# A change to a kernel

A Trainium2 kernel in raw Bass. Each change is traced through the code before it is run; then its result is given, and at the end why.

## The inputs

From the reference program:

~~~python
D_MODEL = 1024
BATCH = 1
SEQ = 256
DEPTH = 1
PLE_DIM = 256
D_CONF = D_MODEL // 2
D_SC = D_MODEL // 2
N_GROUPS_CONF = 8
N_GROUPS_SC = 8
CONF_KERNEL = 31
SC_KERNEL = 3
FFN_KERNEL = 3
D_FF = 2816
EPS = 1e-6
W_IN_COLS = 2 * D_CONF + 3 * D_SC + 2 * D_MODEL
HEAD_DIM = 64
SWA_Q_HEADS = 8
SWA_KV_HEADS = 2
SWA_GROUP = SWA_Q_HEADS // SWA_KV_HEADS
WINDOW = 128
DIFF_HEADS = 4
DIFF_V_DIM = 2 * HEAD_DIM
SWA_WIDTH = SWA_Q_HEADS * HEAD_DIM
DIFF_WIDTH = DIFF_HEADS * DIFF_V_DIM
MIX_WIDTH = SWA_WIDTH + DIFF_WIDTH
QA_COLS = SWA_Q_HEADS * HEAD_DIM
KA_COLS = SWA_KV_HEADS * HEAD_DIM
VA_COLS = SWA_KV_HEADS * HEAD_DIM
QB_COLS = DIFF_HEADS * 2 * HEAD_DIM
KB_COLS = DIFF_HEADS * 2 * HEAD_DIM
VB_COLS = DIFF_HEADS * DIFF_V_DIM
IN_COLS = QA_COLS + KA_COLS + VA_COLS + QB_COLS + KB_COLS + VB_COLS
Q_BLOCK = 128
D_FF_2 = 4 * D_MODEL
CONV_WIDTH = 3
_drawn_inputs = setup_inputs
def setup_inputs(seed=0):
    out = dict(first_inputs(seed))
    for name, value in second_inputs(seed + 1).items():
        if name != "x":
            out[name + "_2"] = value
    return out
def setup_inputs(seed=0):
    import zlib
    import numpy as np
    out = dict(_drawn_inputs(seed))
    spreads = {}
    factors = {'b_gate': 8.0,
     'ln_a_b': 4.768,
     'conv_f_b': 4.076,
     'g_ple': 5.335,
     'diff_lq1_2': 6.161,
     'diff_lk1_2': 5.218,
     'conv_b_2': 3.421,
     'diff_lq2_2': 64.0,
     'diff_lk2_2': 64.0}
    for name, (base, spread) in spreads.items():
        noise = np.random.default_rng([zlib.crc32(name.encode()), seed]).standard_normal(out[name].shape)
        drawn = base * np.exp(spread * noise) if base else spread * noise
        out[name] = __import__('jax').numpy.asarray(drawn.astype(out[name].dtype))
    for name, factor in factors.items():
        out[name] = (out[name] * factor).astype(out[name].dtype)
    return out
~~~

## The kernel

This version passes the check below. Parts that the changes do not touch are left out, as marked.

~~~python
import math
from contextlib import ExitStack
import numpy as np
import concourse.bass as bass
from concourse import mybir
P = 128
TOK = 256
D = 1024
DC = D // P
D_CONF = D_SC = 512
CK = D_CONF // P
TAPS_A, TAPS_B, TAPS_F = 31, 3, 3
# ... lines 13 to 16 left out
HALF = D // 2
HD = 64
# ... lines 19 to 33 left out
RING = 4
# ... lines 35 to 37 left out
RING_PAST = 32
# ... lines 39 to 64 left out
def make_steps():
# ... lines 66 to 68 left out
    for u, tile in enumerate(IN2_TILES):
        at = max(u, 2)
# ... lines 71 to 82 left out
    for i in range(5):
        at = 12 if i == 0 else 13 + 2 * i
# ... lines 85 to 111 left out
IN_DEFERRED = 8
# ... lines 113 to 199 left out
def build(nc, d):
    f32, f32r = mybir.dt.float32, mybir.dt.float32r
    ALU, ACT, AX = mybir.AluOpType, mybir.ActivationFunctionType, mybir.AxisListType
    ds = bass.ds
    with ExitStack() as ctx:
        sem = lambda name: ctx.enter_context(nc.semaphore(name))
        at = [(nc.sbuf_base + 31) // 32 * 32]
        def aligned(offset, size):
            step = 64 if size >= 1024 else 32
            return (offset + step - 1) // step * step
        def sb(name, shape, dt=f32, offset=None, past=0):
            size = 4 * math.prod(shape[1:])
            if offset is not None:
                return nc.alloc_sbuf_tensor_at(name, shape, dt, offset=offset)
            at[0] = aligned(at[0] - past, size) + past
            t = nc.alloc_sbuf_tensor_at(name, shape, dt, offset=at[0])
            at[0] += size
            return t
# ... lines 218 to 227 left out
        inv_ms = sb("inv_ms", [P, 2])
        rstd_in2 = sb("rstd_in2", [P, 2])
        rstd, post_rstd = sb("rstd", [P, 4]), sb("post_rstd", [P, 2])
        minus_half = sb("minus_half", [P, 8])
        o_ss = sb("o_ss", [P, 2, 2])
# ... lines 233 to 241 stand in the diff
        branch_at = aligned(at[0], 4 * DC * TOK)
        branch, o_gain = sb("branch", [P, DC, TOK]), sb("o_gain", [P, 2, D], offset=branch_at)
        h_hi = sb("h_hi", [P, DC, TOK], f32r)
        h_lo = sb("h_lo", [P, DC, TOK], f32r)
        h2_at = at[0]
        h2_hi, h2_lo = sb("h2_hi", [P, DC, TOK], f32r), sb("h2_lo", [P, DC, TOK], f32r)
        side_hi = [sb(f"side_hi{n}", [P, D], f32r, offset=h2_at + 4 * D * n) for n in range(2)]
        side_lo = [sb(f"side_lo{n}", [P, D], f32r, offset=h2_at + 4 * D * (2 + n)) for n in range(2)]
        X_tok = sb("X_tok", [P, 2, D], offset=h2_at)
        branch_tok = sb("branch_tok", [P, 2, D], offset=h2_at + 8 * D)
        src = [sb(f"src{i}", [P, TOK]) for i in range(2)]
        tmp = [sb(f"tmp{i}", [P, TOK]) for i in range(4)]
        sq_at = aligned(at[0], 4 * TOK)
        sq = [sb(f"sq{i}", [P, TOK], offset=sq_at + 4 * TOK * i) for i in range(SQ_RING)]
        at[0] = sq_at + 4 * TOK * SQ_RING
        sq_pair = [sb(f"sq_pair{i}", [P, 2 * TOK], offset=sq_at + 8 * TOK * i) for i in range(SQ_RING // 2)]
# ... lines 258 to 264 left out
        arena = at[0]
        def region(start):
            at_ = [start]
            def place(name, shape, dt=f32):
                size = 4 * math.prod(shape[1:])
                at_[0] = (at_[0] + 63) // 128 * 128 + 64 if dt == f32r else aligned(at_[0], size)
                t = sb(name, shape, dt, offset=at_[0])
# ... lines 272 to 285 left out
        p_raw = place("p_raw", [P, 2, TOK])
        lqk, lprod = place("lqk", [P, 4, HD]), place("lprod", [P, 2, HD])
        p_hi, p_lo = place("p_hi", [P, 2, TOK], f32r), place("p_lo", [P, 2, TOK], f32r)
# ... lines 289 to 303 left out
        bank = [ctx.enter_context(nc.psum_tensor(f"bank{i}", [P, 512], f32)) for i in range(8)]
# ... lines 305 to 314 left out
        def vcol(name, i):
            return vec[:, ds(COL[name] + i, 1)]
# ... lines 317 to 328 left out
        def in_tile(u):
            if u < IN_DEFERRED:
                return a_value[IN_VALUES.index(u)] if u in IN_VALUES else bank[IN_BANKS[u]][:, 0:TOK]
            return bank[slot(u)][:, 0:TOK]
        def s_tile(i):
# ... lines 334 to 341 stand in the diff
            if m < N_SWA:
                return ((0, P + 1), (PIECE, 3 * PIECE - 2))
            return ((0, P), (P, 3 * P))
        def pieces(m):
            step = PIECE if m < N_SWA else P
            return score[:, m % N_SWA, 0:3 * step].rearrange("p (n k) -> p n k", n=3)[:, :, 0:P]
        x_in = [sem(f"x_in{i}") for i in range(4)]
        g_first_in, ident_in, dist_in = sem("g_first_in"), sem("ident_in"), sem("dist_in")
        vec_in, const_in, p_in = sem("vec_in"), sem("const_in"), sem("p_in")
        raw_in = [sem(f"raw_in{i}") for i in range(RING)]
        hi_ready = sem("hi_ready")
# ... lines 353 to 359 stand in the diff
        sq_ready = sem("sq_ready")
        sum_ready = sem("sum_ready")
        pair_sum = sem("pair_sum")
        stat_ready = sem("stat_ready")
        ms_ready = sem("ms_ready")
# ... lines 365 to 419 left out
        def slot(u):
            return u % RING
        def on_side(u):
            return u - UNIT0["out2"] in OUT2_SIDE
        def hi_of(u):
            return side_hi[u - UNIT0["out2"] - OUT2_SIDE[0]] if on_side(u) else w_hi[slot(u)]
        def lo_of(u):
            return side_lo[u - UNIT0["out2"] - OUT2_SIDE[0]] if on_side(u) else w_lo[slot(u)]
# ... lines 428 to 433 left out
        def _(sp):
            def load(name, i, wait, col=0):
                s, n = wait
                if n is not None:
                    sp.wait_ge(lo_ready[s], n)
                sp.dma_start(raw[s][:, col:col + BLOCKS[name] * P],
                             d["w_" + name][ds(i, 1)].rearrange("a p n -> (a p) n")
                             ).then_inc(raw_in[s], 16)
            def load_x(n):
# ... lines 443 to 462 stand in the diff
                         .rearrange("p (c t) -> p c t", c=4)).then_inc(const_in, 16)
# ... lines 464 to 470 stand in the diff
                with sp.Fori(0, full, 1) as it:
                    for j in range(RING):
                        i = first + RING * it + j
                        load(name, i, (slot(base + first + j), it + (base + first + j) // RING),
                             first_col(base + first + j))
                for i in range(first + RING * full, units):
                    load(name, i, (slot(base + i), (base + i) // RING))
                if name == "gate":
                    sp.wait_ge(unit_done, UNIT0["gate"])
                    sp.dma_start(dist[:], d["dist"].rearrange("p (c t) -> p c t", c=2)
                                 ).then_inc(dist_in, 16)
                if name == "up2":
                    sp.wait_ge(h_lo_ready, DEFERRED0["up2"] + DC)
                    sp.wait_ge(sq_ready, SQ["up2", DC - 1])
                    sp.dma_start(post_gain[:], d["post_gain"].partition_broadcast(P)
                                 ).then_inc(post_gain_in, 16)
            for n in range(4):
                b, half = divmod(n, 2)
                sp.wait_ge(out_ready, n + 1)
                sp.dma_start(d["out"][ds(n, 1)].rearrange("a p n -> (a p) n"),
                             X_tok[:, b, o_cols(half)]).then_inc(stored, 16)
            sp.wait_ge(stored, 16 * 4)
        @block.gpsimd
        def _(pool):
            nc.gpsimd.memset(minus_half[:], -0.5).then_inc(pool_const, 1)
            pool.wait_ge(pool_const, 1)
            def rest_of_unit(u, it=0, blocks=None):
                if u < N_UNITS and on_pool(u):
                    s, n = slot(u), (blocks or unit_blocks(u)) * P
                    cols = slice(first_col(u), first_col(u) + n)
                    pool.wait_ge(hi_ready, RING * it + (u + 1))
                    nc.gpsimd.tensor_tensor(w_lo[s][:, cols], raw[s][:, cols],
                                            w_hi[s][:, cols].bitcast(f32), ALU.subtract
                                            ).then_inc(lo_ready[s], 1)
# ... lines 505 to 519 left out
            def fill_pads():
                pool.wait_ge(unit_done, UNIT0["gate"])
# ... lines 522 to 529 left out
            for u in range(1, UNIT0["b_out"] - 1):
                if u + LEAD in (5, 7, 9):
                    pool.wait_ge(lo_ready[slot(u + LEAD - 1)], (u + LEAD - 1) // RING + 1)
                rest_of_unit(u + LEAD)
                if u in (24, 26):
                    c = u // 2 - 12
                    pool.wait_ge(p_hi_ready, c + 1)
                    nc.gpsimd.tensor_tensor(p_lo[:, c, :], p_raw[:, c, :],
                                            p_hi[:, c, :].bitcast(f32), ALU.subtract
# ... lines 539 to 541 left out
            rest_of_unit(UNIT0["b_out"] - 1 + LEAD)
            rest_of_unit(UNIT0["b_out"] + LEAD)
            power("ln")
            for u in range(UNIT0["b_out"] + 1, UNIT0["o"]):
                rest_of_unit(u + LEAD)
            for c in range(DC):
                rest_of_unit(UNIT0["o"] + c + LEAD)
                add_square("up", c)
            for j in range(RING):
                rest_of_unit(UNIT0["up"] + j + LEAD)
# ... lines 552 to 600 left out
            for c in range(DC):
                if c > 0:
                    rest_of_unit(UNIT0["out2"] + c + LEAD)
# ... lines 604 to 612 left out
            for j in range(RING):
                u = UNIT0["up2"] + j + LEAD
                if j == 2:
                    pool.wait_ge(lo_ready[slot(u - 1)], (u - 1) // RING + 1)
                rest_of_unit(u)
                if j == 0:
                    power("up2")
            with pool.Fori(1, FC2 // 2, 1) as it:
                for j in range(RING):
                    rest_of_unit(UNIT0["up2"] + j + LEAD, it, 8)
            for c in range(DC):
                for r in range(4):
                    rest_of_unit(UNIT0["down2"] + 4 * c + r + LEAD)
# ... lines 626 to 630 left out
        def _(act):
            def round_unit(u, it=0, blocks=None):
                s, n = slot(u), (blocks or unit_blocks(u)) * P
                cols = slice(first_col(u), first_col(u) + n)
                act.wait_ge(raw_in[s], 16 * it + 16 * (u // RING + 1))
                if on_side(u):
                    act.wait_ge(unit_done, UNIT0["out2"])
                elif u >= RING:
                    act.wait_ge(unit_done, RING * it + (u - RING + 1))
                nc.scalar.activation(hi_of(u)[:, cols], raw[s][:, cols], ACT.Copy).then_inc(hi_ready, 1)
            def ahead(u):
                if u + LEAD < N_UNITS:
                    round_unit(u + LEAD)
            def square(name, c, source, scale=1.0):
# ... lines 645 to 651 left out
                elif (name, c) not in ADD:
                    if NORM.get(name, 0) > 0:
# ... lines 654 to 661 left out
            def gained(name, c, gain):
                nc.scalar.activation((h2_hi if name in ("in", "in2") else h_hi)[:, c, :],
                                     X[:, c, :], ACT.Copy, scale=gain).then_inc(h_hi_ready, 1)
# ... lines 665 to 668 left out
            def keep_scales(name, parts=1):
                act.wait_ge(rbc_ready, NORM[name] + 1)
                nc.scalar.activation(scales[:, 0:parts, :].rearrange("p s t -> p (s t)"),
                                     rbc_of(name)[:, 0:parts * TOK], ACT.Copy).then_inc(scales_ready, 1)
            def round_chunk(n, hi):
                act.wait_ge(src_ready, n + 1)
                nc.scalar.activation(hi, src[n % 2][:], ACT.Copy).then_inc(op_hi, 1)
            def load_table(function):
                nc.scalar.activation(unused, zeros, function)
            act.dma_start(g_first[:], d["vec"][:, COL["g_mix"]:COL["g_mix"] + DC]
                          ).then_inc(g_first_in, 16)
            act.wait_ge(memset_done, 1)
            load_table(ACT.Sigmoid)
            act.wait_ge(g_first_in, 16)
# ... lines 683 to 698 stand in the diff
                                     ACT.Square).then_inc(sq_ready, 2)
            for u in range(3):
                ahead(u)
            keep_scales("in")
            def gate_sigmoid(i):
                act.wait_ge(scaled, 2 * i + 2)
                nc.scalar.activation(ev[i][:], in_tile(2 * i + 1), ACT.Sigmoid).then_inc(sig_ready, 1)
            def round_in(c):
                round_chunk(CHUNK0["h_in"] + c, h_hi[:, c, :])
# ... lines 708 to 719 left out
            ahead(7)
            round_in(6)
            round_in(7)
            gate_sigmoid(2)
            gate_sigmoid(3)
# ... lines 725 to 735 stand in the diff
                    if r == 0 and i > 0:
                        round_s(i - 1)
                    if r == 0:
                        act.wait_ge(unit_done, u + 1)
                        act.wait_ge(pad_ready, i + 1)
                        nc.scalar.activation(ev[i][:], in_tile(u), ACT.Copy
                                             ).then_inc(sig_ready, 1)
            act.wait_ge(vec_in, 16)
            for n in range(2 * DC):
# ... lines 745 to 752 left out
                act.wait_ge(unit_done, u + 1)
                g, c, b = (gate_b, n, DC + n) if n < DC else (gate_a, n - DC, n - DC)
                nc.scalar.activation(g[:, c, :], in_tile(u), ACT.Sigmoid,
                                     bias=vcol("b_gate", b)).then_inc(gates_ready, 1)
            def keep_embedding(i):
                act.wait_ge(unit_done, UNIT0["ple"] + i + 1)
                nc.scalar.activation(branch[:, 2 * i:2 * i + 2, :].rearrange("p c t -> p (c t)"),
                                     bank[slot(TILE0["ple"] + i)][:], ACT.Copy
# ... lines 761 to 784 left out
            for i in range(4):
# ... lines 786 to 788 left out
                nc.scalar.activation(h2_hi[:, 2 * i:2 * i + 2, :].rearrange("p c t -> p (c t)"),
                                     bank[slot(TILE0["a_out"] + i)][:], ACT.Copy).then_inc(op_hi, 2)
# ... lines 791 to 793 left out
            def round_hidden(n0, j, q):
                act.wait_ge(src_ready, j + (SRC_BEFORE[n0] + 1))
                nc.scalar.activation(f_hi[:, ds(j, 1), :], src[q][:], ACT.Copy).then_inc(op_hi, 1)
# ... lines 797 to 799 left out
            def keep_x(b):
                act.wait_ge(xT_done, b + 1)
                for half in range(2):
                    nc.scalar.activation(X_tok[:, b, o_cols(half)], xT_ps[b][half][:], ACT.Copy
                                         ).then_inc(xT_kept, 1)
            def keep_branch_tok(b, half):
                act.wait_ge(branchT_done, b + 1)
                nc.scalar.activation(branch_tok[:, b, o_cols(half)], branch_ps[b][half][:], ACT.Copy,
                                     scale=post_rstd[:, b:b + 1]).then_inc(branchT_kept, 1)
            def feed_forward(name, it, value_conv, w, b, first=False, last_blocks=None, turn=0):
                base, n0 = UNIT0[name], FF_CHUNK0[name]
                per_pair = 2 if value_conv else 1
                for n in range(RING):
                    q, r = divmod(n, 2)
                    j = 2 * it + q
                    if not (first and n in (1, 2)):
                        round_unit(base + n + LEAD, it, last_blocks if n >= RING - LEAD else 8)
# ... lines 817 to 876 left out
            def copy_v(i):
# ... lines 878 to 880 left out
                nc.scalar.activation(to, bank[slot(IN2_TILE["v_T", i])][:, 0:TOK].rearrange(
                    "p (b n) -> p b n", b=2), ACT.Copy).then_inc(v_ready, 1)
# ... lines 883 to 905 left out
            def round_y(c):
                act.wait_ge(yT_done, (c // 2 * 2 + 2) if c < 4 else c + 1)
                nc.scalar.activation(y_hi[:, c, :], y_tile(c), ACT.Copy, scale=y_gain(c)).then_inc(op_hi, 1)
# ... lines 909 to 915 left out
            def scale_first(m):
                act.wait_ge(den_done, DEN[m])
                for b, (lo, hi) in enumerate(block_cols(m)):
                    nc.scalar.activation(score[:, m % N_SWA, lo:hi], score[:, m % N_SWA, lo:hi],
                                         ACT.Copy, scale=rden[:, m, b:b + 1]).then_inc(first_scaled, 1)
# ... lines 921 to 956 left out
            def keep_branch(name, norm, c, unit, gain):
                act.wait_ge(unit_done, unit + 1)
# ... lines 959 to 981 left out
            def o_squares(half, b):
                if b == 0:
                    act.wait_ge(half_done, half + 1)
                else:
                    act.wait_ge(unit_done, UNIT0["down2"] + 16 * (half + 1))
# ... lines 987 to 990 left out
            for r in range(32):
                ahead(UNIT0["down2"] + r)
# ... lines 993 to 1001 left out
        def _(dve):
            def rest_of_unit(u, it=0, blocks=None):
                if on_pool(u):
                    return
                s, n = slot(u), (blocks or unit_blocks(u)) * P
                cols = slice(first_col(u), first_col(u) + n)
                dve.wait_ge(hi_ready, RING * it + (u + 1))
                nc.vector.tensor_tensor(lo_of(u)[:, cols], raw[s][:, cols],
                                        hi_of(u)[:, cols].bitcast(f32), ALU.subtract
                                        ).then_inc(lo_ready[s], 1)
            def ahead(u):
                if u + LEAD < N_UNITS:
                    rest_of_unit(u + LEAD)
            def gained_rest(name, c, gain):
                hi, lo = (h2_hi, h2_lo) if name in ("in", "in2") else (h_hi, h_lo)
                dve.wait_ge(h_hi_ready, DEFERRED0[name] + c + 1)
                nc.vector.scalar_tensor_tensor(lo[:, c, :], X[:, c, :], gain,
                                               hi[:, c, :].bitcast(f32), ALU.mult, ALU.subtract
# ... lines 1020 to 1044 left out
            def scale_in(u):
                dve.wait_ge(unit_done, u + 1)
                if u == 0:
                    dve.wait_ge(scales_ready, SCALES["in"])
                nc.vector.tensor_tensor(in_tile(u), in_tile(u), scales[:, 0, :], ALU.mult
                                        ).then_inc(scaled, 1)
            def scale_tile(name, n, t, u, it=0, turn=0):
                dve.wait_ge(unit_done, RING * it + (u + 1))
# ... lines 1053 to 1059 left out
            def rest_of_chunk(n, hi, lo):
                dve.wait_ge(op_hi, n + 1)
                nc.vector.tensor_tensor(lo, src[n % 2][:], hi.bitcast(f32), ALU.subtract
                                        ).then_inc(op_lo, 1)
            nc.vector.memset(zeros, 0.0).then_inc(memset_done, 1)
            nc.vector.memset(ones_over[:, 0:P], 1.0 / D_CONF).then_inc(memset_done, 1)
            nc.vector.memset(ones_over[:, P:P + 1], 1.0 / D).then_inc(memset_done, 1)
# ... lines 1067 to 1086 stand in the diff
                    dve.wait_ge(sum_ready, ADD["in", 2 * n - 2])
                both = sumsq[:].rearrange("p s t -> p (s t)")
                nc.vector.tensor_tensor(both, sq_pair[n - 1][:], both, ALU.add).then_inc(sum_ready, 2)
            def conv_steps(first, last):
                for n in range(first, min(last, 2 * TAPS_A)):
# ... lines 1092 to 1113 left out
            def in_sources(first):
                for c in (first, first + 1):
                    n = CHUNK0["h_in"] + c
# ... lines 1117 to 1120 left out
            def in_rests(first):
                for c in (first, first + 1):
                    rest_of_chunk(CHUNK0["h_in"] + c, h_hi[:, c, :], h_lo[:, c, :])
            def pad_a(i):
                dve.wait_ge(sig_ready, i + 1)
                nc.vector.tensor_tensor(a_value[i], in_tile(2 * i), ev[i][:], ALU.mult
# ... lines 1127 to 1142 left out
            dve.wait_ge(src_ready, CHUNK0["h_in"] + DC)
# ... lines 1144 to 1152 left out
            def rest_s(i):
                dve.wait_ge(op_hi, CHUNK0["s"] + i + 1)
                nc.vector.tensor_tensor(s_lo[:, i, :], s_tile(i), s_hi[:, i, :].bitcast(f32),
                                        ALU.subtract).then_inc(op_lo, 1)
            for i in range(CK):
                for r in range(3):
                    u = 8 + 3 * i + r
                    ahead(u)
                    if r == 1:
                        dve.wait_ge(sig_ready, CK + i + 1)
                        dve.wait_ge(unit_done, u + 1)
                        nc.vector.tensor_tensor(cv_pad[:, i, TAPS_B - 1:], in_tile(u),
                                                ev[i][:], ALU.mult).then_inc(pad_ready, 1)
                    if r == 2:
                        dve.wait_ge(sconv_step, 3 * i + 3)
                        dve.wait_ge(unit_done, u + 1)
# ... lines 1169 to 1190 left out
            def gate_branch(i):
                dve.wait_ge(unit_done, UNIT0["b_out"] + i + 1)
# ... lines 1193 to 1198 left out
            for c in range(CK):
                nc.vector.tensor_tensor(conv[:, c, :], conv[:, c, :], rbc[:, 0:TOK],
                                        ALU.subtract).then_inc(ln_step, 1)
# ... lines 1202 to 1257 left out
            def gated(i):
                dve.wait_ge(unit_done, UNIT0["a_out"] + i + 1)
# ... lines 1260 to 1397 left out
            def copy_out(tile, unit):
                kind, i = tile
                source = bank[slot(IN2_TILE[tile])]
                dve.wait_ge(unit_done, UNIT0["in2"] + unit + 1)
# ... lines 1402 to 1583 left out
        def _(pe):
# ... lines 1585 to 1588 left out
            def unit_here(u, it=0):
                pe.wait_ge(lo_ready[slot(u)], it + (u // RING + 1))
            def products(ps, s, block0, ks, hi, lo, start, stop, ready=None, w=None):
                w_of = w or (w_hi[s], w_lo[s])
                for n, k in enumerate(ks):
                    if ready is not None:
                        pe.wait_ge(*ready(k))
                    b = block0 + n
                    wh, wl = (part[:, b * P:(b + 1) * P] for part in w_of)
                    nc.tensor.matmul(ps, wh, hi[:, k, :], start=start and n == 0, stop=False)
                    nc.tensor.matmul(ps, wh, lo[:, k, :], start=False, stop=False)
                    last = nc.tensor.matmul(ps, wl, hi[:, k, :], start=False,
                                            stop=stop and n == len(ks) - 1)
                return last
            def lagging(tiles, ks, hi, lo, hi_here, lo_here, start, stop):
                for k in list(ks) + [None]:
# ... lines 1605 to 1610 left out
                    if k != ks[0]:
                        behind = ks[-1] if k is None else k - 1
                        pe.wait_ge(*lo_here(behind))
                        for ps, s in tiles:
                            last = nc.tensor.matmul(ps, w_hi[s][:, behind * P:(behind + 1) * P],
                                                    lo[:, behind, :], start=False,
                                                    stop=stop and k is None)
                            if stop and k is None:
                                last.then_inc(unit_done, 1)
# ... lines 1620 to 1623 left out
            def chunk_ready(name):
                return lambda k: (op_lo, CHUNK0[name] + k + 1)
            def deferred_ready(name):
                return lambda k: (h_lo_ready, DEFERRED0[name] + k + 1)
            def mean_squares(name):
# ... lines 1629 to 1642 left out
                for n in range(len(parts)):
                    for b in range(2):
                        for k, part in enumerate(sums):
                            if part is last_sq and b == 0:
                                pe.wait_ge(sq_ready, SQ[parts[n], chunks - 1])
                            last = nc.tensor.matmul(stat_of(name)[:, 2 * n + b:2 * n + b + 1],
                                                    part[:, n, b * P:(b + 1) * P], col,
                                                    start=k == 0, stop=k == len(sums) - 1)
                last.then_inc(stat_ready, 1)
            def broadcast_rsqrt(name):
# ... lines 1653 to 1655 left out
                for n, values in enumerate(sources):
                    for b in range(2):
                        last = nc.tensor.transpose(
                            rbc_of(name)[:, (2 * n + b) * P:(2 * n + b + 1) * P],
                            values[:, b:b + 1].broadcast_to([P, P]), ident[:])
                last.then_inc(rbc_ready, 1)
            def plain_units(name, count, hi, lo, ready=None, norm=None, start=0):
                for i in range(start, count):
                    u, t = UNIT0[name] + i, TILE0[name] + i
                    unit_here(u)
                    bank_free(t)
                    products(bank[slot(t)][:, 0:TOK], slot(u), 0, range(DC), hi, lo, True, True,
                             ready if i == 0 else None).then_inc(unit_done, 1)
# ... lines 1669 to 1672 left out
            def first_pair(name, hi, lo, rounded, ready, norm=None, late=2):
                u, t = UNIT0[name], TILE0[name]
                tiles = [(bank[slot(t + n)][:, 0:TOK], slot(u + n)) for n in range(2)]
                for n, (ps, s) in enumerate(tiles):
                    unit_here(u + n)
                    bank_free(t + n)
                    products(ps, s, 0, range(DC - late), hi, lo, True, False,
                             ready if n == 0 else None)
                lagging(tiles, range(DC - late, DC), hi, lo, rounded, ready, False, True)
# ... lines 1682 to 1689 left out
            def rounded_first(u):
                ps = in_tile(u)
                for k in range(DC):
                    wh = w_hi[slot(u)][:, k * P:(k + 1) * P]
                    nc.tensor.matmul(ps, wh, h2_hi[:, k, :], start=k == 0, stop=False)
                    nc.tensor.matmul(ps, wh, h2_lo[:, k, :], start=False, stop=False)
                unit_here(u)
                for k in range(DC):
# ... lines 1698 to 1729 stand in the diff
                        pe.wait_ge(ident_in, 16)
                        broadcast_rsqrt("in")
                products(in_tile(u), slot(u), first, range(first, DC), hi, lo,
                         first == 0, True, ready).then_inc(unit_done, 1)
            with pe.Fori(0, 2, 1) as it:
                for n in range(RING):
                    unit_here(24 + n, it)
                    bank_free(24 + n, it, RING)
                    products(bank[slot(24 + n)][:, 0:TOK], slot(24 + n), 0, range(DC), h_hi, h_lo,
                             True, True).then_inc(unit_done, 1)
            for u in range(IN_STATIC, UNIT0["b_out"]):
                unit_here(u)
                bank_free(u)
                products(bank[slot(u)][:, 0:TOK], slot(u), 0, range(DC), h_hi, h_lo, True, True
                         ).then_inc(unit_done, 1)
                if u == LN_MEAN:
                    for c in range(CK):
                        if c == 0:
                            pe.wait_ge(conv_step, 4 * TAPS_A)
                        last = nc.tensor.matmul(rbc[:, 0:TOK], ones_over[:, 0:P], conv[:, c, :],
                                                start=c == 0, stop=c == CK - 1)
                    last.then_inc(mean_ready, 1)
            def paired_units(name, i, k, hi, lo, ready):
                u, t = UNIT0[name] + i, TILE0[name] + i
                unit_here(u)
                bank_free(t)
                for half in range(2):
                    last = products(bank[slot(t)][:, half * TOK:(half + 1) * TOK], slot(u), half * k,
                                    range(k), hi, lo, True, True,
                                    ready if i == 0 and half == 0 else None)
                last.then_inc(unit_done, 1)
            for i in range(4):
                paired_units("b_out", i, CK, s_hi, s_lo, chunk_ready("s"))
# ... lines 1763 to 1766 left out
            for i in range(4):
                paired_units("ple", i, 2, p_hi, p_lo, lambda k: (p_lo_ready, k + 1))
            for i in range(4):
                paired_units("a_out", i, CK, a_hi, a_lo, chunk_ready("a"))
            first_pair("o", h2_hi, h2_lo, chunk_rounded("mix"), chunk_ready("mix"), late=4)
            plain_units("o", DC, h2_hi, h2_lo, start=2)
            def up_units(it):
                for n in range(RING):
                    u, t = UNIT0["up"] + n, TILE0["up"] + n
                    unit_here(u, it)
                    bank_free(t + RING, it - 1, (4, 2)[n % 2])
                    products(bank[slot(t)][:, 0:TOK], slot(u), 0, range(DC), h_hi, h_lo, True, True
                             ).then_inc(unit_done, 1)
            first_pair("up", h_hi, h_lo, deferred_rounded("up"), deferred_ready("up"), norm="up")
            for n in (2, 3):
                u, t = UNIT0["up"] + n, TILE0["up"] + n
                unit_here(u)
                bank_free(t)
                products(bank[slot(t)][:, 0:TOK], slot(u), 0, range(DC), h_hi, h_lo, True, True
                         ).then_inc(unit_done, 1)
# ... lines 1787 to 1790 left out
            def down_tile(name, i, t, it, per_tile, ready=None):
                k = BLOCKS[name]
                for r in range(per_tile):
                    u = UNIT0[name] + per_tile * i + r
                    unit_here(u, it)
# ... lines 1796 to 1800 left out
                    products(bank[slot(t)][:, 0:TOK], slot(u), 0, range(k * r, k * r + k),
                             f_hi, f_lo, r == 0, r == per_tile - 1, ready).then_inc(unit_done, 1)
            for i in range(DC):
                down_tile("down", i, TILE0["down"] + i, 0, 2, chunk_ready("f") if i == 0 else None)
            plain_units("gate", DC, h_hi, h_lo, deferred_ready("gate"), "gate")
            def project(u):
                t = IN2_TILE[IN2_TILES[u]]
                unit_here(UNIT0["in2"] + u)
# ... lines 1809 to 1815 left out
                products(bank[slot(t)][:, 0:TOK], slot(UNIT0["in2"] + u), first, range(first, DC),
                         h2_hi, h2_lo, first == 0, True).then_inc(unit_done, 1)
            def transpose_v(i):
# ... lines 1819 to 1821 left out
                for b in range(2):
                    last = nc.tensor.transpose(bank[slot(t)][:, b * P:(b + 1) * P],
                                               v_T[i % 2][:, b * P:(b + 1) * P], ident[:])
                last.then_inc(vT_done, 1)
            def score_part(m, b):
# ... lines 1827 to 1833 left out
                cols = slice(0, P) if b == 0 else slice(P, 3 * P)
# ... lines 1835 to 1845 left out
            def transposes(m):
# ... lines 1847 to 1854 left out
                for n in range(3):
                    last = nc.tensor.transpose(probT_ps[:, n * P:(n + 1) * P], source[:, n, :],
                                               ident[:])
                last.then_inc(trans_done, 1)
            def value_product(m):
                kind, h = MAPS[m][:2] if m < N_SWA else ("diff", m - N_SWA)
                width = HD if kind == "swa" else P
                cols = slice(HD * (h // 4), HD * (h // 4) + HD) if kind == "swa" \
# ... lines 1863 to 1876 left out
            def y_transposes(c):
# ... lines 1878 to 1886 left out
                for b in range(2):
                    y = (y_a if c < 4 else y_b)[:, b, (c % 4) * P:(c % 4 + 1) * P]
                    last = nc.tensor.transpose(y_tile(c)[:, b * P:(b + 1) * P], y, ident[:])
                last.then_inc(yT_done, 1)
            def out2_part(i, first, end):
# ... lines 1892 to 1900 left out
                last = products(out2_tile(i), slot(u), first, range(first, end), y_hi, y_lo,
                                first == 0, end == DC, chunk_ready("y"), (hi_of(u), lo_of(u)))
                if end == DC:
                    last.then_inc(unit_done, 1)
# ... lines 1905 to 1934 left out
            def x_transposes(b):
                for c in range(DC):
                    last = nc.tensor.transpose(xT_ps[b][c // 4][:, c % 4 * P:(c % 4 + 1) * P],
                                               X[:, c, b * P:(b + 1) * P], ident[:])
                last.then_inc(xT_done, 1)
            def branch_transposes(b, first, end):
                for c in range(first, end):
                    last = nc.tensor.transpose(branch_ps[b][c // 4][:, c % 4 * P:(c % 4 + 1) * P],
                                               branch[:, c, b * P:(b + 1) * P], ident[:])
                if end == DC:
                    last.then_inc(branchT_done, 1)
# ... lines 1946 to 1963 left out
            for first, end in ((0, DC // 2), (DC // 2, DC)):
                last = products(ff_tile("up2", 3, 0), slot(u + 3), first, range(first, end),
# ... lines 1966 to 1968 left out
            last.then_inc(unit_done, 1)
            def up2_units(it, turn):
                for n in range(RING):
                    u, t = UNIT0["up2"] + n, TILE0["up2"] + n
                    unit_here(u, it)
# ... lines 1974 to 1977 left out
                    products(ff_tile("up2", n, turn), slot(u), 0, range(DC), h_hi, h_lo, True, True
                             ).then_inc(unit_done, 1)
# ... lines 1980 to 1983 left out
            def token_products(half, b, u, j, k, start, stop):
                to, tok = o_tile(half, b)[:], slice(b * P, (b + 1) * P)
                cols = slice(first_col(u) + j * HALF, first_col(u) + (j + 1) * HALF)
                wh, wl = (w[slot(u)][:, cols] for w in (w_hi, w_lo))
# ... lines 1988 to 1990 left out
            for half in range(2):
                for b in range(2):
                    bank_free(TILE0["down2"] - RING + 2 * half + b)
                by_unit = FC2 // 2 if half == 0 else FC2 // 2 - RING
                for r in range(by_unit):
                    u, end = UNIT0["down2"] + 16 * half + r, r == FC2 // 2 - 1
                    unit_here(u)
                    if half == 0:
                        for k in (2 * r, 2 * r + 1):
                            pe.wait_ge(*chunk_ready("f2")(k))
                    for b in range(2):
                        for j in range(2):
                            last = token_products(half, b, u, j, 2 * r + j,
                                                  r == 0 and j == 0, end and j == 1)
                        if b == 0 and end:
                            last.then_inc(half_done, 1)
                    last.then_inc(unit_done, 1)
            for b in range(2):
                for r in range(FC2 // 2 - RING, FC2 // 2):
                    u = UNIT0["down2"] + 16 + r
                    if b == 0:
                        unit_here(u)
                    for j in range(2):
                        last = token_products(1, b, u, j, 2 * r + j, False,
                                              r == FC2 // 2 - 1 and j == 1)
                    if b == 1:
                        last.then_inc(unit_done, 1)
                if b == 0:
                    last.then_inc(half_done, 1)
def units_of(w, k_blocks, order=None):
    K, N = w.shape
    t = w.reshape(K // P, P, N // P, P).transpose(2, 0, 1, 3)
    if order is not None:
        t = t[order]
    t = t.reshape(-1, k_blocks, P, P).transpose(0, 2, 1, 3)
    return t.reshape(-1, P, k_blocks * P)
def kernel(**inputs):
# ... lines 2028 to 2030 left out
    def columns(v):
        v = v.reshape(-1, v.shape[-1])
        return v.reshape(v.shape[0], -1, P).transpose(2, 1, 0).reshape(P, -1)
    def feature_major(x):
        return x.reshape(TOK, -1, P).transpose(2, 1, 0).reshape(P, -1)
# ... lines 2036 to 2041 left out
    q_a = w2[:, 0:512].reshape(D, 2, 4, HD).transpose(0, 2, 1, 3).reshape(D, 512)
# ... lines 2043 to 2046 left out
    weights = {
        "in": units_of(a["w_in"][0], 8, in_order),
        "b_out": units_of(a["w_b_out"][0], 8), "ple": units_of(a["w_ple"][0], 4),
        "a_out": units_of(a["w_a_out"][0], 8), "o": units_of(a["w_o"][0], 8),
        "up": units_of(a["w_up"][0], 8, up_order), "down": units_of(a["w_down"][0], 11),
        "gate": units_of(a["w_ple_gate"][0], 8), "in2": w_in2,
        "out2": units_of(a["w_out_2"][0], 8), "up2": units_of(a["w_up_2"][0], 8, up2_order),
# ... lines 2054 to 2059 stand in the diff
        vectors[name] = v.reshape(-1, 2 * FC2, P)[:, up2_order].reshape(-1, 2 * D_FF2)
    q, k = np.arange(P)[:, None], np.arange(P)[None, :]
    diag = np.where(q >= k, q - k, MASKED)
    swa = np.concatenate([diag, np.where(q < k, P + q - k, MASKED), diag], axis=1)
    diff = np.concatenate([diag, P + q - k, diag], axis=1)
    arrays = {f"w_{name}": w for name, w in weights.items()}
    arrays["x"] = feature_major(a["x"][0]).reshape(P, 4, 2 * TOK).transpose(1, 0, 2)
# ... lines 2067 to 2081 left out
    out = r.results[0]["out"].reshape(2, 2, P, HALF).transpose(0, 2, 1, 3)
    return np.ascontiguousarray(out).reshape(1, TOK, D)
~~~

## The check

Each version is built for the chip and then run in the instruction-level simulator with its race detector on. The run must end, and the outputs must be finite and agree with the reference within bounds. A version can fail by a data race, a semaphore race, a deadlock, NaN or inf, wrong values, a read of memory that it has not written, or a refusal by the build. The simulator fills memory that was never written with NaN and refuses most reads of bytes that still belong to an earlier tile.

## Change 1, to the kernel above

~~~diff
--- before.py
+++ after.py
@@ -233,9 +233,10 @@
         o_ms, o_rstd = sb("o_ms", [P, 2]), sb("o_rstd", [P, 2])
         zeros, unused = ones_over[:, P + 1:P + 2], ones_over[:, P + 2:P + 3]
         UNIT_MAX = max(b for _, _, b in PHASES) * P
-        raw = [sb(f"raw{i}", [P, UNIT_MAX], past=RING_PAST) for i in range(RING)]
-        w_hi = [sb(f"w_hi{i}", [P, UNIT_MAX], f32r, past=RING_PAST) for i in range(RING)]
-        w_lo = [sb(f"w_lo{i}", [P, UNIT_MAX], f32r, past=RING_PAST) for i in range(RING)]
+        raw_ring = sb("raw", [P, RING, UNIT_MAX], past=RING_PAST)
+        w_hi_ring = sb("w_hi", [P, RING, UNIT_MAX], f32r, past=RING_PAST)
+        w_lo_ring = sb("w_lo", [P, RING, UNIT_MAX], f32r, past=RING_PAST)
+        raw, w_hi, w_lo = ([ring[:, s] for s in range(RING)] for ring in (raw_ring, w_hi_ring, w_lo_ring))
         x_at = aligned(at[0], 4 * DC * TOK)
         X, post_gain = sb("X", [P, DC, TOK]), sb("post_gain", [P, D], offset=x_at)
         o_sq = sb("o_sq", [P, HALF], offset=x_at + 4 * D)
@@ -334,8 +335,8 @@
             return in_tile(10 + 3 * i)
         def o_tile(half, b):
             return bank[UP2_BANKS[2 * half + b]]
-        def first_half(half):
-            return slice(half * DC // 2 * P, (half + 1) * DC // 2 * P)
+        def piece(ring, i):
+            return ring[:, 0:2, 2 * i * P:2 * (i + 1) * P]
         def o_cols(half):
             return slice(HALF * half, HALF * half + HALF)
         def block_cols(m):
@@ -353,7 +354,8 @@
         lo_ready = [sem(f"lo_ready{i}") for i in range(RING)]
         unit_done = sem("unit_done")
         src_ready = sem("src_ready")
-        first_in, first_hi, first_lo = sem("first_in"), sem("first_hi"), sem("first_lo")
+        first_in = [sem(f"first_in{i}") for i in range(2)]
+        first_hi, first_lo = sem("first_hi"), sem("first_lo")
         op_hi, op_lo = sem("op_hi"), sem("op_lo")
         p_hi_ready, p_lo_ready = sem("p_hi_ready"), sem("p_lo_ready")
         sq_src = sem("sq_src")
@@ -443,20 +445,18 @@
                 sp.dma_start(X[:, 2 * n:2 * n + 2, :],
                              d["x"][ds(n, 1)].rearrange("a p (c t) -> (a p) c t", c=2)
                              ).then_inc(x_in[n], 16)
-            def load_first(half, done):
-                sp.dma_start(raw[0][:, first_half(half)],
-                             d["w_in"][ds(0, 1)].rearrange("a p n -> (a p) n")[:, first_half(half)]
+            def load_first(i, done):
+                sp.dma_start(piece(raw_ring, i),
+                             d["w_first"][ds(i, 1)].rearrange("a p (u n) -> (a p) u n", u=2)
                              ).then_inc(done, 16)
-            load_x(0)
-            load_first(0, first_in)
-            load_x(1)
-            load_first(1, raw_in[0])
-            load_x(2)
-            load_x(3)
-            load("in", 1, (1, None))
+            for i in range(4):
+                load_x(i)
+                load_first(i, first_in[i] if i < 2 else raw_in[i - 2])
             load("in", 2, (2, None))
             sp.dma_start(ident[:], d["ident"]).then_inc(ident_in, 16)
             load("in", 3, (3, None))
+            for i in range(RING, 2 * RING):
+                load("in", i, (slot(i), 1))
             sp.dma_start(vec[:], d["vec"]).then_inc(vec_in, 16)
             sp.dma_start(p_raw[:], d["p"].rearrange("p (c t) -> p c t", c=2)).then_inc(p_in, 16)
             sp.dma_start(lqk[:], d["lqk"].partition_broadcast(P)
@@ -464,7 +464,7 @@
             sp.dma_start(sinks[:], d["sinks"].partition_broadcast(P)).then_inc(const_in, 16)
             for name, units, _ in PHASES:
                 base = UNIT0[name]
-                first = RING if name in ("in", "down2") else 0
+                first = {"in": 2 * RING, "down2": RING}.get(name, 0)
                 for i in range(first if name == "down2" else 0):
                     load(name, i, (slot(base + i), (base + i) // RING), first_col(base + i))
                 full = (units - first) // RING
@@ -683,16 +683,12 @@
             for c in range(DC):
                 act.wait_ge(x_in[c // 2], 16)
                 gained("in", c, g_first[:, c:c + 1])
-                if c == 1:
-                    act.wait_ge(first_in, 16)
-                    nc.scalar.activation(w_hi[0][:, first_half(0)], raw[0][:, first_half(0)], ACT.Copy
-                                         ).then_inc(first_hi, 1)
-                if c == 3:
-                    act.wait_ge(raw_in[0], 16)
-                    nc.scalar.activation(w_hi[0][:, first_half(1)], raw[0][:, first_half(1)], ACT.Copy
-                                         ).then_inc(hi_ready, 1)
-            for u in (1, 2):
-                round_unit(u)
+                if c % 2 == 1:
+                    i = c // 2
+                    act.wait_ge(first_in[i] if i < 2 else raw_in[i - 2], 16)
+                    nc.scalar.activation(piece(w_hi_ring, i), piece(raw_ring, i), ACT.Copy
+                                         ).then_inc(first_hi if i < 2 else hi_ready, 1)
+            round_unit(2)
             for n in range(DC // 2):
                 to = sumsq[:].rearrange("p s t -> p (s t)") if n == 0 else sq_pair[n - 1][:]
                 nc.scalar.activation(to, X[:, 2 * n:2 * n + 2, :].rearrange("p c t -> p (c t)"),
@@ -725,11 +721,12 @@
             def round_s(i):
                 act.wait_ge(src_ready, CHUNK0["s"] + i + 1)
                 nc.scalar.activation(s_hi[:, i, :], s_tile(i), ACT.Copy).then_inc(op_hi, 1)
-            act.wait_ge(p_in, 16)
-            for c in range(2):
-                nc.scalar.activation(p_hi[:, c, :], p_raw[:, c, :], ACT.Copy
-                                     ).then_inc(p_hi_ready, 1)
             for i in range(CK):
+                if i == 2:
+                    act.wait_ge(p_in, 16)
+                    for c in range(2):
+                        nc.scalar.activation(p_hi[:, c, :], p_raw[:, c, :], ACT.Copy
+                                             ).then_inc(p_hi_ready, 1)
                 for r in range(3):
                     u = 8 + 3 * i + r
                     ahead(u)
@@ -1067,20 +1064,24 @@
             for i in (0, 1):
                 nc.vector.memset(a_pad[i][:, 0:TAPS_A - 1], 0.0).then_inc(memset_done, 1)
             nc.vector.memset(cv_pad[:, :, 0:TAPS_B - 1], 0.0).then_inc(memset_done, 1)
-            def rest_of_first(half, here, done):
-                dve.wait_ge(*here)
-                nc.vector.tensor_tensor(w_lo[0][:, first_half(half)], raw[0][:, first_half(half)],
-                                        w_hi[0][:, first_half(half)].bitcast(f32), ALU.subtract
-                                        ).then_inc(done, 1)
+            def rest_of_first(i):
+                dve.wait_ge(first_hi if i < 2 else hi_ready, i % 2 + 1)
+                if i < 3:
+                    nc.vector.tensor_tensor(piece(w_lo_ring, i), piece(raw_ring, i),
+                                            piece(w_hi_ring, i).bitcast(f32), ALU.subtract
+                                            ).then_inc(first_lo, 1)
+                    return
+                cols = slice(6 * P, DC * P)
+                for u in range(2):
+                    nc.vector.tensor_tensor(w_lo[u][:, cols], raw[u][:, cols],
+                                            w_hi[u][:, cols].bitcast(f32), ALU.subtract
+                                            ).then_inc(lo_ready[u], 1)
             dve.wait_ge(g_first_in, 16)
             for c in range(DC):
                 gained_rest("in", c, g_first[:, c:c + 1])
-                if c == 1:
-                    rest_of_first(0, (first_hi, 1), first_lo)
-                if c == 3:
-                    rest_of_first(1, (hi_ready, 1), lo_ready[0])
-            for u in (1, 2):
-                rest_of_unit(u)
+                if c % 2 == 1:
+                    rest_of_first(c // 2)
+            rest_of_unit(2)
             for n in range(1, DC // 2):
                 dve.wait_ge(sq_ready, 2 * n + 2)
                 if n > 1:
@@ -1698,32 +1699,33 @@
                     last = nc.tensor.matmul(ps, w_lo[slot(u)][:, k * P:(k + 1) * P], h2_hi[:, k, :],
                                             start=False, stop=k == DC - 1)
                 last.then_inc(unit_done, 1)
-            for u in range(24):
-                if u > 1:
-                    unit_here(u)
+            for i in range(4):
+                if i < 3:
+                    pe.wait_ge(first_lo, i + 1)
+                for u in range(2):
+                    if i == 3:
+                        unit_here(u)
+                    last = products(in_tile(u), u, 2 * i, (2 * i, 2 * i + 1), h2_hi, h2_lo,
+                                    i == 0, i == 3, deferred_ready("in"))
+                    if i == 3:
+                        last.then_inc(unit_done, 1)
+            pe.wait_ge(hi_ready, 3)
+            rounded_first(2)
+            for u in range(3, 24):
+                unit_here(u)
                 if u in IN_FREE:
                     name, n = IN_FREE[u]
                     pe.wait_ge(sems[name], n)
                 elif u >= 12:
                     bank_free(u)
                 early = u < IN_DEFERRED
-                ready = deferred_ready("in") if u == 0 else \
-                    chunk_ready("h_in") if u == IN_DEFERRED else None
+                ready = chunk_ready("h_in") if u == IN_DEFERRED else None
                 hi, lo = (h2_hi, h2_lo) if early else (h_hi, h_lo)
                 first = 0
-                if u == 0:
-                    first = DC // 2
-                    pe.wait_ge(first_lo, 1)
-                    products(in_tile(0), 0, 0, range(first), hi, lo, True, False, ready)
-                    unit_here(0)
-                if u == 1:
-                    pe.wait_ge(hi_ready, u + 1)
-                    rounded_first(u)
-                    continue
-                if u in (2, 3):
-                    first = DC - 2 if u == 2 else DC // 2
+                if u in (3, 4):
+                    first = 2
                     products(in_tile(u), slot(u), 0, range(first), hi, lo, True, False)
-                    if u == 2:
+                    if u == 3:
                         pe.wait_ge(memset_done, 3)
                         mean_squares("in")
                     else:
@@ -2054,6 +2056,7 @@
         "down2": a["w_down_2"][0].reshape(FC2 // 2, 2, P, 2, HALF).transpose(3, 0, 2, 1, 4)
                  .reshape(FC2, P, D),
     }
+    weights["first"] = weights["in"][:2].reshape(2, P, 4, 2 * P).transpose(2, 1, 0, 3).reshape(4, P, 4 * P)
     vectors = {name: a[name] for name, _ in VEC_COLS}
     for name in ("conv_w_2", "conv_b_2"):
         v = vectors[name]
~~~

### Trace

1. The hunks in diff order.
   - Allocation: twelve buffers `raw{i}`, `w_hi{i}`, `w_lo{i}` become three rings `[P, RING, UNIT_MAX]`; `raw`, `w_hi`, `w_lo` become lists of slices.
   - `piece(ring, i)` replaces `first_half`: columns `256*i` to `256*i+255` of slots 0 and 1.
   - `first_in` becomes two semaphores.
   - SP: four piece loads beside the four x loads; units 4 to 7 are loaded before `vec`; the loop for "in" starts at 8.
   - ACT: units 0 and 1 are rounded as four pieces; `p_hi` moves to `i == 2`.
   - DVE: `rest_of_first(i)` covers both units.
   - PE: units 0 and 1 are interleaved, unit 2 uses `rounded_first`, the mean squares go inside unit 3 and the broadcast inside unit 4.
   - Host: `weights["first"]`.

2. Do the rings move any address? The "down" phase has `D_FF / P = 22` blocks in units of 11, so a unit of 11 blocks gives 1408 columns, 5632 bytes, which is 88 * 64. The old rule put each buffer at an address 32 past a multiple of 64, and 5632 keeps that residue, so the old buffers were already back to back. A ring takes 4 * 5632 = 22528 bytes from the same start. Later uses such as `raw[s][:, cols]` slice a slice, as `score[...].rearrange(...)[:, :, 0:P]` does. Space and addresses are unchanged at that unit size; any other whole block is 512 bytes, also a multiple of 64.

3. Does the host layout match the piece? `weights["in"][:2]` is (2, 128, 1024). `reshape(2, P, 4, 2 * P)` splits the columns into four runs of 256; `transpose(2, 1, 0, 3)` gives (piece, partition, unit, column), and the last reshape gives (4, 128, 512). On SP `"a p (u n) -> (a p) u n"` with `u=2` gives [128, 2, 256], the shape of `piece(raw_ring, i)`. Partitions stay in dim 0, as the Trainium skill's SBUF page requires, and later dims step inside the row. "first" enters `arrays` as `w_first` through the comprehension. How `d` is built from `arrays` is left out.

4. Semaphores of the pieces. SP: pieces 0 and 1 raise `first_in[0]`, `first_in[1]`; piece 2 raises `raw_in[0]` to 16, piece 3 `raw_in[1]` to 16. ACT waits on each of these by 16 at c = 1, 3, 5, 7. Each semaphore has one DMA in flight: the next on `raw_in[0]` is unit 4, issued after `lo_ready[0] >= 1`, which follows ACT's use of piece 3 and DVE's use of its part in slot 0. The DMA page's warning about two DMAs sharing a semaphore does not apply. `first_hi` goes 1, 2; `hi_ready` goes 1, 2 for pieces 2 and 3, then 3 at `round_unit(2)`. The value 2 after units 0 and 1 is what the generic `hi_ready >= u + 1` counts expect.

5. DVE: `i % 2 + 1` gives waits `first_hi` 1, 2 and `hi_ready` 1, 2. The first three subtractions raise `first_lo` to 1, 2, 3. At i = 3 two subtractions on columns 768 to 1023 raise `lo_ready[0]` and `lo_ready[1]` to 1. Is raw slot 1 wholly read when `lo_ready[1]` is 1? Pieces 0 to 2 were read by earlier instructions of the strict FIFO VectorE queue. PE additionally waits on `first_lo` 1 to 3 for the earlier pieces before reading them, so its reads do not rest on that. SP's overwrite rests on the in-order end of VectorE instructions, and the skill states that an unheld instruction may start early. `lo_ready[1]` is raised by the last of these subtractions, so it stands behind the earlier ones. No disorder is found.

6. Loads 4 to 7 and the loop. `load("in", i, (slot(i), 1))` waits `lo_ready[s] >= 1` for units 0 to 3. "in" has 4608 / 128 = 36 units. With first 8, `full = 7`: trip 0 loads 8 to 11 on `lo_ready >= 2`, trip 3 loads 20 to 23 on 5, trip 6 loads 32 to 35 on 8. Unit 28 is the eighth use of slot 0, so 8 is right. The remainder `range(36, 36)` is empty.

7. Can the early waits of SP block `vec` and `p` so that something stops? Load 7 needs `lo_ready[3] >= 1`, so unit 3 must be rounded. ACT's `ahead(0)` needs `raw_in[3]`, issued before load 4; `LEAD` is 3 since rounding by `ahead` follows unit 2. Before it ACT needs only x, `g_first` and pieces. The DVE lines printed up to the sums need `g_first_in`, not `vec_in`. `ident` is loaded before load 4, which the broadcast needs. The DVE lines between the sums and its unit 3 are partly left out; nothing printed there asks for `vec_in`.

8. PE on units 0 and 1. For i = 0 the ready waits are k = 0, 1; `products(in_tile(u), u, 2 * i, (2 * i, 2 * i + 1), ...)` uses b = k for each. The start flag is set only at i = 0, n = 0, and stop only at i = 3, n = 1. `unit_here(0)` and `unit_here(1)` close the last pieces; `unit_done` rises 1 then 2, keeping unit order. ACT's rewrite of `w_hi[0]` for unit 4 waits `unit_done >= 1`.

9. Two accumulation groups are now open together. The PSUM page says a second start in the same bank and quadrant clears the first group's bits, giving wrong sums. Do `in_tile(0)` and `in_tile(1)` share a bank? `in_tile` returns `bank[IN_BANKS[u]][:, 0:TOK]`, or `a_value[...]` for value units. The tables and `a_value` are left out. Bank tiles all use columns 0 to 255, so two such tiles cannot share a bank while both live; a value tile in a bank's upper half would be the only way. The printed lines show no such sharing, so the suspicion stays open.

10. Unit 2: PE waits `hi_ready >= 3`, runs `rounded_first(2)`, which calls `unit_here(2)` before the low-part products and raises `unit_done` to 3. All of `h2_hi` and `h2_lo` was awaited at k = 7 in i = 3. `continue` is gone because the loop starts at 3.

11. Units 3 and 4: two blocks, then the statistics, then `first = 2` onward, so blocks 2 to 7 finish the group. `memset_done >= 3` still precedes `mean_squares`. The broadcast now needs unit 4 first: `lo_ready[0] >= 2`. Its rounding is ACT's `ahead(1)`, before `keep_scales("in")`, needing `unit_done >= 1` and load 4, both reachable. Could the low part of unit 4 sit behind the scales? Pool begins its loop at `rest_of_unit(4)`; DVE's order there, and the entry of `IN_FREE` for unit 4 if one exists, are left out. An entry waiting for `scales_ready` there would hang; no printed line shows one. The bank of the statistics against `in_tile(3)`, and of `rbc` against `in_tile(4)`, is likewise set by left-out tables.

12. `p_hi` at `i == 2`: ACT waits `p_in` just before `ahead(14)`. SP issued `p_raw` after load 7, needing nothing from ACT beyond unit 3. Pool first asks `p_hi_ready` at u = 24, after unit 27's low part; ACT reaches unit 27 at `ahead(24)`, past this point. PE reads `p_lo` only in "ple". No cycle.

13. Weighing: every printed count, shape and slot closes. The riskiest new access is the interleaved accumulation of units 0 and 1, whose addressing is closed by `b = block0 + n` and the single start per tile, while their separate banks depend on left-out tables. Next is the broadcast placed behind unit 4, closed on the ACT side by `ahead(1)` preceding `keep_scales("in")`. With no fault shown, the forecast is that the version passes; the residual risk is a shared bank or a hang around unit 4.

Verdict before the run: it passes the check (chance of passing: 80 in 100).

### Result

The version passed the check. It also gave the right result on a Trainium2 chip.

## Why change 1 passed

A near version read memory that it had not written, or went out of bounds:

~~~text
RuntimeError: Attempt to read data for sbuf tensor w_hi0_72 (id: 29) accessed memory that's potentially conflicting with
  - first_w_hi_81 (line 213, 
~~~

From that version to this one:

~~~diff
--- before.py
+++ after.py
@@ -234,11 +234,8 @@
         zeros, unused = ones_over[:, P + 1:P + 2], ones_over[:, P + 2:P + 3]
         UNIT_MAX = max(b for _, _, b in PHASES) * P
-        ring_at = aligned(at[0] - RING_PAST, 4 * UNIT_MAX) + RING_PAST
-        raw = [sb(f"raw{i}", [P, UNIT_MAX], past=RING_PAST) for i in range(RING)]
-        w_hi = [sb(f"w_hi{i}", [P, UNIT_MAX], f32r, past=RING_PAST) for i in range(RING)]
-        w_lo = [sb(f"w_lo{i}", [P, UNIT_MAX], f32r, past=RING_PAST) for i in range(RING)]
-        first_raw, first_w_hi, first_w_lo = (
-            sb(f"first_{name}", [P, 2, UNIT_MAX], dt, offset=ring_at + RING * n * 4 * UNIT_MAX)
-            for n, (name, dt) in enumerate((("raw", f32), ("w_hi", f32r), ("w_lo", f32r))))
+        raw_ring = sb("raw", [P, RING, UNIT_MAX], past=RING_PAST)
+        w_hi_ring = sb("w_hi", [P, RING, UNIT_MAX], f32r, past=RING_PAST)
+        w_lo_ring = sb("w_lo", [P, RING, UNIT_MAX], f32r, past=RING_PAST)
+        raw, w_hi, w_lo = ([ring[:, s] for s in range(RING)] for ring in (raw_ring, w_hi_ring, w_lo_ring))
         x_at = aligned(at[0], 4 * DC * TOK)
         X, post_gain = sb("X", [P, DC, TOK]), sb("post_gain", [P, D], offset=x_at)
@@ -339,6 +336,6 @@
         def o_tile(half, b):
             return bank[UP2_BANKS[2 * half + b]]
-        def piece(tile, i):
-            return tile[:, :, 2 * i * P:2 * (i + 1) * P]
+        def piece(ring, i):
+            return ring[:, 0:2, 2 * i * P:2 * (i + 1) * P]
         def o_cols(half):
             return slice(HALF * half, HALF * half + HALF)
@@ -450,5 +447,5 @@
                              ).then_inc(x_in[n], 16)
             def load_first(i, done):
-                sp.dma_start(piece(first_raw, i),
+                sp.dma_start(piece(raw_ring, i),
                              d["w_first"][ds(i, 1)].rearrange("a p (u n) -> (a p) u n", u=2)
                              ).then_inc(done, 16)
@@ -690,5 +687,5 @@
                     i = c // 2
                     act.wait_ge(first_in[i] if i < 2 else raw_in[i - 2], 16)
-                    nc.scalar.activation(piece(first_w_hi, i), piece(first_raw, i), ACT.Copy
+                    nc.scalar.activation(piece(w_hi_ring, i), piece(raw_ring, i), ACT.Copy
                                          ).then_inc(first_hi if i < 2 else hi_ready, 1)
             round_unit(2)
@@ -1071,6 +1068,6 @@
                 dve.wait_ge(first_hi if i < 2 else hi_ready, i % 2 + 1)
                 if i < 3:
-                    nc.vector.tensor_tensor(piece(first_w_lo, i), piece(first_raw, i),
-                                            piece(first_w_hi, i).bitcast(f32), ALU.subtract
+                    nc.vector.tensor_tensor(piece(w_lo_ring, i), piece(raw_ring, i),
+                                            piece(w_hi_ring, i).bitcast(f32), ALU.subtract
                                             ).then_inc(first_lo, 1)
                     return
~~~

Units 0 and 1 are now written as pieces spanning two slots but read slot by slot. SP, ACT and DVE write through `piece(raw_ring, i)`, `piece(w_hi_ring, i)` and `piece(w_lo_ring, i)`, except that DVE writes the last piece slot by slot through `w_lo[u]`. `products` reads `w_hi[s]` and `w_lo[s]`. The line that keeps this right is `raw, w_hi, w_lo = ([ring[:, s] for s in range(RING)] for ring in (raw_ring, w_hi_ring, w_lo_ring))`: each slot is a view of the very tensor that the pieces write.

The near version kept four tensors per kind and laid `first_raw`, `first_w_hi`, `first_w_lo` over their bytes with `offset=ring_at + RING * n * 4 * UNIT_MAX`. Its ACT wrote `piece(first_w_hi, i)`. The message refuses a read of `w_hi0` because of `first_w_hi`: the simulator tracks bytes by the tensor that wrote them. The reader is not named. Likely it is PE's first matmul on unit 0, released by `first_lo` at 1, before DVE reads `w_hi[u]` at `i == 3`. The deciding rule comes from the message and the stated check, not from a skill page.

Counts also hold: `first_lo` reaches 3, `hi_ready` is 2 after both units, and loads 4 to 7 wait for `lo_ready[s]` at 1.

The trace in hindsight. The forecast was right. Steps 4, 5, 6 and 8 carried it with the semaphore counts and block indices. One sentence of step 7 is false: before `ahead(0)` ACT needs more than x, `g_first` and the pieces, since it also waits for `memset_done` at 1 and, in `round_unit(2)`, for `raw_in[2]` at 16. Load 2 is issued before load 4 and the memset waits for nothing, so the conclusion stands. There is a gap, though: step 2 shows that addresses do not move and that `raw[s][:, cols]` is a slice of a slice, but does not ask under which tensor the pieces are written, which is what the near version got wrong; step 13 ranks the interleaved accumulation first instead. Step 9 (`IN_BANKS`, `a_value`), step 11 (`IN_FREE`, the banks of the statistics and of `rbc`), and parts of steps 3 and 7 rested on left-out lines. The simulator run settles the doubt about a hang around unit 4. The correct result on the chip, with the simulator's, speaks against a shared bank for units 0 and 1.

To carry over. When a change writes several ring slots in one instruction and reads them slot by slot, check that writer and reader are views of one tensor; this simulator refused a read under one name of bytes written under another, although the addresses were meant to be equal. Overlaid tensors as such are not refused: the kernel keeps `sq_pair` over `sq` and `o_gain` over `branch`.
